# A change to a kernel

A Trainium2 kernel in raw Bass. Each change is traced through the code before it is run; then its result is given, and at the end why.

## The inputs

From the reference program:

~~~python
D_MODEL = 1024
BATCH = 1
SEQ = 256
DEPTH = 2
N_A = DEPTH // 2
N_B = DEPTH - N_A
GLA_HEADS = 4
GLA_DK = (D_MODEL // 2) // GLA_HEADS
GLA_DV = D_MODEL // GLA_HEADS
GLA_GATE_RANK = 16
GLA_TAU = 16.0
GLA_CHUNK = 64
GLA_COLS = (GLA_HEADS * GLA_DK, GLA_HEADS * GLA_DK, GLA_HEADS * GLA_DV, GLA_HEADS * GLA_DV, GLA_GATE_RANK)
GLA_SPLITS = list(np.cumsum(GLA_COLS)[:-1].tolist())
GLA_IN = int(sum(GLA_COLS))
DIFF_HEADS = 8
DIFF_DH = 64
DIFF_VD = 2 * DIFF_DH
Q_BLOCK = 128
MLP_HIDDEN = 4 * D_MODEL
NORM_EPS = 1e-6
DEPTH_2 = 1
MEM_LEN = 256
EPS = 1e-6
NEG_INF = -1e30
CONV_DIM = D_MODEL
CONV_KERNEL = 31
SSD_INNER = 2 * D_MODEL
SSD_HEAD_DIM = 64
SSD_HEADS = SSD_INNER // SSD_HEAD_DIM
SSD_GROUPS = 4
SSD_STATE = 128
SSD_CONV = 4
SSD_CHUNK = 128
SSD_XBC = SSD_INNER + 2 * SSD_GROUPS * SSD_STATE
ATTN_HEADS = 16
ATTN_KV_HEADS = 4
ATTN_HEAD_DIM = 64
ATTN_DIM = ATTN_HEADS * ATTN_HEAD_DIM
ATTN_KV_DIM = ATTN_KV_HEADS * ATTN_HEAD_DIM
ATTN_WINDOW = 128
def setup_inputs(seed=0):
    out = dict(first_inputs(seed))
    for name, value in second_inputs(seed + 1).items():
        if name != "x":
            out[name + "_2"] = value
    return out
def setup_inputs(seed=0):
    import zlib
    import numpy as np
    out = dict(_drawn_inputs(seed))
    spreads = {}
    factors = {'a_head_norm': 4.422,
     'kv_norm': 6.182,
     'k_norm': 8.0,
     'b_norm': 8.0,
     'b_q_norm': 8.0,
     'b_lambda': 8.0,
     'b_head_norm': 7.392,
     'rel_table_2': 8.0,
     'norm_mix_2': 8.0,
     'gate_bias_2': 8.0,
     'conv_dw_b_2': 8.0,
     'conv_ln_g_2': 8.0,
     'conv_ln_b_2': 25.029,
     'ssd_conv_b_2': 8.0,
     'ssd_D_2': 64.0,
     'ssd_norm_g_2': 8.0,
     'attn_q_norm_2': 8.0,
     'attn_k_norm_2': 8.0,
     'attn_sinks_2': 33.061,
     'norm_xattn_2': 8.0,
     'norm_mem_2': 8.0,
     'xattn_q_norm_2': 8.0,
     'xattn_k_norm_2': 8.0,
     'norm_mlp_2': 6.603}
    for name, (base, spread) in spreads.items():
        noise = np.random.default_rng([zlib.crc32(name.encode()), seed]).standard_normal(out[name].shape)
        drawn = base * np.exp(spread * noise) if base else spread * noise
        out[name] = __import__('jax').numpy.asarray(drawn.astype(out[name].dtype))
    for name, factor in factors.items():
        out[name] = (out[name] * factor).astype(out[name].dtype)
    return out
~~~

## The kernel

This version passes the check below. Parts that the changes do not touch are left out, as marked.

~~~python
from contextlib import ExitStack
import numpy as np
import concourse.bass as bass
from concourse import mybir
F32 = mybir.dt.float32
F32R = mybir.dt.float32r
BF16 = mybir.dt.bfloat16
ALU = mybir.AluOpType
ACT = mybir.ActivationFunctionType
AX = mybir.AxisListType
P = 128
D = 1024
T = 256
KC = D // P
NT = T // P
EPS = 1e-6
NEG = -1e30
GLA_HEADS, GLA_RANK, GLA_TAU = 4, 16, 16.0
DIFF_HEADS, DIFF_DH = 8, 64
# ... lines 20 to 25 stand in the diff
HID_GROUPS = 4
BAND = 3 * P
XZ = [("xbc", n // 5 * 3 + n % 5 // 2) if n % 5 % 2 == 0 else ("z", n // 5 * 2 + n % 5 // 2) for n in range(40)]
def taps_of(chunks):
    pairs = [chunks[i:i + 2] for i in range(0, len(chunks), 2)]
    return [(i, k) for pair in pairs for k in range(TAPS) for i in pair]
DVE_TAPS, POOL_TAPS = taps_of([6, 7]), taps_of([0, 1, 2, 3, 4, 5])
PAIR_ADDS = TAPS - 1
DOWN = [[(k, n) for k in (j // 2 * 2, j // 2 * 2 + 1) for n in range(j % 2 * 4, j % 2 * 4 + 4)] for j in range(4)]
DOWN += [[(k, n) for n in (2 * p, 2 * p + 1) for k in range(4, 8)] for p in range(4)]
DIFF_OUT = [[(k, n) for k in (j // 2 * 2, j // 2 * 2 + 1) for n in range(j % 2 * 4, j % 2 * 4 + 4)] for j in range(6)]
# ... lines 37 to 51 left out
HI_SLOTS = 4
BANKS = 4
# ... lines 54 to 65 left out
PARAMS = [
# ... lines 67 to 70 left out
    ("xq_norm", 2), ("xk_norm", 2), ("norm_mlp2", 8), ("dt_bias", SSD_HEADS), ("A_log", SSD_HEADS),
    ("sinks", SWA_HEADS), ("b_lambda", 4 * DIFF_DH), ("w_z", KC * GLA_RANK), ("w_dt", KC * SSD_HEADS),
# ... lines 73 to 78 left out
CONSTS = [("ident", P), ("bones", P), ("upto", P), ("after", P), ("oh", BAND)]
CCOL, NCON = {}, 0
for _name, _width in CONSTS:
    CCOL[_name] = NCON
# ... lines 83 to 86 left out
def program(nc, w_d, par_d, con_d, gm_d, x_d, mem_d, band_d, out_d):
    ctx = ExitStack()
    with ctx:
        def sb(name, shape, dt=F32):
            return ctx.enter_context(nc.sbuf_tensor(name, shape, dt))
        def sem(name):
            return ctx.enter_context(nc.semaphore(name))
        raw = sb("raw", [P, RING, 2, D])
        w_hi = sb("w_hi", [P, HI_SLOTS, KC, P], F32R)
        w_lo = sb("w_lo", [P, HI_SLOTS, KC, P], BF16)
        H = sb("H", [P, KC, T])
        par = sb("par", [P, NPAR])
        con = sb("con", [P, NCON])
        ones = sb("ones", [P, P])
        ident_b = sb("ident_b", [P, P], BF16)
        later_b = sb("later_b", [P, P], BF16)
        eps = sb("eps", [P, 1])
        one = sb("one", [P, 1])
        sumsq = sb("sumsq", [P, T])
        sqtmp = sb("sqtmp", [P, T])
        lnt = sb("lnt", [P, 2, T])
        lnt_tok = sb("lnt_tok", [P, NT])
        rstd = sb("rstd", [P, T])
        rstd_mem = sb("rstd_mem", [P, T])
        rtok = sb("rtok", [P, NT])
        rtok_mem = sb("rtok_mem", [P, NT])
        hn_sqb = sb("hn_sqb", [P, 2, T])
        hn_rb = sb("hn_rb", [P, 2, T])
        gains = sb("gains", [P, 16])
        ARENA = 20480
        arena = sb("arena", [P, ARENA])
        ps = ctx.enter_context(nc.psum_tensor("ps", [P, 8, 512], F32))
        class XSet:
            def __init__(self, name):
                self.both = sb(name + "_both", [P, KC, 2, T], F32R)
                self.hi, self.lo = self.both[:, :, 0], self.both[:, :, 1]
                self.bf = sb(name + "_bf", [P, KC, T], BF16)
# ... lines 124 to 127 left out
        def ccol(name, rows=P, n=P):
            return con[0:rows, CCOL[name]:CCOL[name] + n]
        ident, bones, upto_m, after_m = ccol("ident"), ccol("bones"), ccol("upto"), ccol("after")
        class Cut:
            def __init__(self, at=0):
                self.at = at
            def __call__(self, *shape, rows=P):
                n = int(np.prod(shape))
                a = arena[0:rows, self.at:self.at + n]
# ... lines 137 to 148 left out
        g_v = cut(NT, D)
        g_gate = cut(KC, T)
        g_la = cut(NT, 512)
        g_lt = cut(NT, 512)
        decayed_at = cut.at
        g_ke = cut(2, (LEVELS + 1) * P)
        g_qe = cut(2, (LEVELS + 1) * P)
        g_kx, g_qx = cut(GLA_HEADS, P), cut(GLA_HEADS, P)
        g_sm = cut((LEVELS + 1) * P)
        g_att = cut(GLA_HEADS, 3, P)
        g_z = cut(T, rows=GLA_RANK + 1 + 15)
        small_hi, small_lo = sb("small_hi", [P, KC * SSD_HEADS], F32R), sb("small_lo", [P, KC * SSD_HEADS], BF16)
# ... lines 161 to 166 stand in the diff
        g_ro = cut(2, T)
        cut = Cut()
        m_relu, m_sq = cut(2, T), cut(2, T)
        cut = Cut(1024)
        d_k, d_q = cut(DIFF_HEADS, T), cut(DIFF_HEADS, T)
        d_v = cut(NT, D)
        d_p = cut(2, 2, T)
        d_a0 = cut(2, T)
        d_a = cut(2, T)
        d_at = cut(2, T)
# ... lines 177 to 182 left out
        w_row = cut(BAND, rows=SWA_HEADS)
        cut = Cut(0)
        s_small = cut(12, NT * SSD_HEADS)
# ... lines 186 to 198 left out
        s_xd = cut(2, NT, 512)
# ... lines 200 to 209 left out
        w_v = cut(NT, 256)
# ... lines 211 to 219 left out
        x_v = cut(NT, D)
# ... lines 221 to 235 left out
        set_done, bf_set, pad_set = sem("set_done"), sem("bf_set"), sem("pad_set")
        sq_step = sem("sq_step")
        stat_mm, ln_done, rstd_done = sem("stat_mm"), sem("ln_done"), sem("rstd_done")
        sq_done = sem("sq_done")
        hn_sq, hn_mm, hn_ln, hn_r, hn_out = [sem("hn_" + n) for n in ("sq", "mm", "ln", "r", "out")]
        out_done = sem("out_done")
        band_set, band_mm, band_out, band_in = sem("band_set"), sem("band_mm"), sem("band_out"), [sem("band_in0"), sem("band_in1")]
        dve_step = sem("dve_step")
        act_step = sem("act_step")
        ga = {n: sem("g_" + n) for n in ("z", "zs", "logit", "abs", "sp", "la", "d", "e", "qk", "s", "m", "silu",
                                         "c", "x", "o", "sq", "og", "n", "r", "on")}
# ... lines 247 to 253 stand in the diff
        xa = {n: sem("x_" + n) for n in ("sq", "mm", "r", "out", "s", "max", "p", "n", "t", "pt", "o")}
        block = ctx.enter_context(nc.Block())
        def stat_rstd():
            return ps[:, 6, 0:T]
        def stat_tok():
            return ps[:, 6, T:T + NT]
        def down_sums(n):
            return ps[:, 4 + n // 2, n % 2 * T:(n % 2 + 1) * T]
        def down_pair(p):
            return ps[:, 4 + p, :].rearrange("p (n t) -> p n t", n=2)
# ... lines 264 to 267 left out
        def diff_sums(n):
            return gate_sums(n)
        def gla_out(h):
            return ps[:, (2, 2, 4, 6)[h], :]
        def gla_sums(h):
            return ps[:, (3, 3, 5, 7)[h], 0:T]
        def head_sums_at(k):
            return ps[:, 2 if DIFF_HEADS <= k < 2 * DIFF_HEADS or k >= HN_Q else 4 + k % 2, 0:T]
        def diff_scores_at():
            return ps[:, DIFF_BANK:DIFF_BANK + 2, :]
        def diff_norm_at(h):
# ... lines 279 to 284 stand in the diff
            return ps[:, 6, i % 2 * T:(i % 2 + 1) * T]
        def swa_scores_at():
            return ps[:, SWA_BANK:SWA_BANK + 2, :]
        @block.sync
        def _(sp):
            sp.dma_start(pcol("a_norm", 0, KC), par_d[:, 0:KC]).then_inc(norm_in, 16)
            for half in range(2):
                sp.dma_start(H[:, 4 * half:4 * half + 4], x_d[:, 4 * half:4 * half + 4]).then_inc(in_done[half], 16)
            for s in range(RING):
                sp.dma_start(raw[:, s].rearrange("p a b -> p (a b)"), w_d[s]).then_inc(slab_in[s], 16)
                if s == 0:
                    sp.dma_start(par[:, KC:], par_d[:, KC:]).then_inc(par_done, 16)
                if s == 1:
                    sp.dma_start(con[:], con_d).then_inc(con_done, 16)
# ... lines 299 to 311 left out
        def _(pe):
# ... lines 313 to 334 left out
            def opening_chunk(c, j, X, build, evicted):
                s, bank, late = j % HI_SLOTS, j % BANKS, (6, 7)
# ... lines 337 to 352 left out
                products(late)
                rests(late).then_inc(gemm_done, 1)
            def token_half(c, X, build, banks=BANKS):
                t = c % 2
                first, bank = c - t, c % banks
                s = slice(first % HI_SLOTS, first % HI_SLOTS + 2)
                at = slice(t * P, (t + 1) * P)
# ... lines 360 to 393 left out
            def stats(nu, row, tok):
# ... lines 395 to 399 left out
                if tok:
                    for t in range(NT):
# ... lines 402 to 438 left out
            for k in range(KC):
                at = slice(k * GLA_RANK, k * GLA_RANK + P)
# ... lines 441 to 443 left out
            for k in range(KC):
                at = slice(k * GLA_RANK, k * GLA_RANK + P)
# ... lines 446 to 450 left out
            for t in range(NT):
# ... lines 452 to 454 left out
            def decays(u):
                h, t = u // 2, u % 2
                if u == 0:
                    pe.wait_ge(mask_done, 16)
                    pe.wait_ge(ga["la"], NT)
# ... lines 460 to 465 left out
            def scores(u):
# ... lines 467 to 471 left out
                at = slice(t * P, (t + 1) * P)
# ... lines 473 to 488 left out
            def attend(h):
# ... lines 490 to 496 left out
                for half in range(2):
                    f = slice(h * T + half * P, h * T + (half + 1) * P)
# ... lines 499 to 503 left out
            def head_norm(h):
                pe.wait_ge(ga["sq"], h + 1)
# ... lines 506 to 552 left out
            mm(ps[0:SWA_HEADS, 7, 0:BAND], par[0:33, PCOL["rel"]:PCOL["rel"] + SWA_HEADS], con[0:33, CCOL["oh"]:CCOL["oh"] + BAND],
# ... lines 554 to 563 left out
            def diff_scores(u):
# ... lines 565 to 569 left out
                for c in range(2):
                    rows = slice(64 * c, 64 * c + 64)
                    mm(s[:, c, 0:(t + 1) * P], d_q[rows, h, t * P:(t + 1) * P], d_k[rows, h, 0:(t + 1) * P],
# ... lines 573 to 576 left out
            def diff_norm(h):
                pe.wait_ge(da["sq"], h + 1)
                mm(diff_norm_at(h), ones[:], d_sq[:, h % 2], start=True, stop=True).then_inc(da["n"], 1)
            def out_squares(j):
# ... lines 581 to 584 left out
                for i, part in enumerate(parts):
                    for a, (k, n) in enumerate(part, len(part) * i):
                        pe.wait_ge(XB.lo_done, KC * XB_DO + k + 1)
                        mm(diff_sums(n), w_hi[:, s, a], XB.hi[:, k], start=k == 0 and n % 2 == 0, stop=False)
                        mm(diff_sums(n), w_hi[:, s, a], XB.lo[:, k], start=False, stop=False)
                    pe.wait_ge(lo_done, c + 1)
                    for a, (k, n) in enumerate(part, len(part) * i):
                        pe.wait_ge(XB.bf_done, KC * XB_DO + k + 1)
                        last = mm(diff_sums(n), w_lo[:, s, a], XB.bf[:, k], start=False, stop=k == KC - 1 and n % 2 == 1)
                    if i + 1 < len(parts):
                        last.then_inc(da["half"], 1)
# ... lines 596 to 602 stand in the diff
                h, t = u // 2, u % 2
                if u + 1 < 2 * DIFF_HEADS:
                    diff_scores(u + 1)
                b = 6 + h % 2
                pe.wait_ge(da["a"], u + 1)
                if u:
                    pe.wait_ge(da["at"], u)
                if t == 0 and h >= 2:
                    pe.wait_ge(da["on"], h - 1)
                for k in range(t + 1):
                    last = nc.tensor.transpose(ps[:, b, k * P:(k + 1) * P], d_a[:, u % 2, k * P:(k + 1) * P], ident)
# ... lines 614 to 636 left out
            for k in range(KC):
                mm(ps[0:SSD_HEADS, 4, 0:T], dt_hi[:, k], XA.hi[:, k], start=k == 0, stop=False)
                mm(ps[0:SSD_HEADS, 4, 0:T], dt_hi[:, k], XA.lo[:, k], start=False, stop=False)
            for k in range(KC):
                last = mm(ps[0:SSD_HEADS, 4, 0:T], dt_lo[:, k], XA.bf[:, k], start=False, stop=k == KC - 1)
# ... lines 642 to 645 left out
            for t in range(NT):
                last = nc.tensor.transpose(ps[:, 5, t * SSD_HEADS:(t + 1) * SSD_HEADS], dt_rows[:, t * P:(t + 1) * P],
                                           ident[0:SSD_HEADS, 0:SSD_HEADS])
            last.then_inc(sa["dt"], 1)
            chunks(C_CONV + 3, 5, XA, None)
            for c0, n in ((C_CONV + 8, 1), (C_XZ, 4)):
                with pe.Fori(0, n) as r:
                    for j in range(8):
                        chunk(c0 + 8 * r + j, c0 + j, XA, None)
            chunks(C_XZ + 32, 4, XA, None)
            pe.wait_ge(sa["da"], 1)
            da_m = s_small[:, 6]
# ... lines 658 to 663 stand in the diff
            pe.wait_ge(ca["add"], len(POOL_TAPS) // 2 // TAPS * PAIR_ADDS)
            for k in range(KC):
                last = mm(ps[:, 5, 0:T], ones[:], c_out[:, k], start=k == 0, stop=k == KC - 1)
            last.then_inc(ca["mean"], 1)
            chunks(C_XZ + 36, 2, XA, None)
            pe.wait_ge(ca["sq"], 1)
            for k in range(KC):
                last = mm(ps[:, 5, T:2 * T], ones[:], c_in[:, k, 0:T], start=k == 0, stop=k == KC - 1)
            last.then_inc(ca["var"], 1)
            chunks(C_XZ + 38, 2, XA, None)
            def ssd_group(g, c0):
# ... lines 675 to 691 left out
                for t in range(NT):
                    if g or t:
                        pe.wait_ge(sa["xd"], 3 * g + 2 * t)
                    if g and t == 0:
                        pe.wait_ge(sa["r"], g)
                    for k in range(4):
                        last = nc.tensor.transpose(ps[:, 4, k * P:(k + 1) * P], s_xbc[:, 4 * g + k, t * P:(t + 1) * P], ident)
                    last.then_inc(sa["x"], 1)
                    if g:
                        fill(1 + t)
                def quad(q, t):
                    n = (2 * g + q) * NT + t
                    if n:
# ... lines 705 to 711 stand in the diff
                    last.then_inc(sa["c"], 1)
                for q in range(2):
                    for t in range(NT):
                        quad(q, t)
                        fill(3 + 2 * q + t)
                        n = (2 * g + q) * NT + t
                        pe.wait_ge(sa["sc"], n + 1)
                        pe.wait_ge(sa["xd"], 3 * g + 3)
                        if n >= 2 and t == 0:
                            pe.wait_ge(sa["yd"], 2 * (2 * g + q))
                        for i in range(4):
                            half = slice(64 * (i % 2), 64 * (i % 2) + 64)
                            ch = i // 2
                            last = mm(ps[half, 6, ch * T + t * P:ch * T + (t + 1) * P],
                                      s_xd[:, g % 2, t, (4 * q + i) * 64:(4 * q + i + 1) * 64], s_sc[:, n % 2, i * P:(i + 1) * P],
                                      start=True, stop=True)
                        if t == 1:
                            for ch in range(2):
                                cc = 2 * q + ch
# ... lines 731 to 738 stand in the diff
                    n = 4 * g + k
                    pe.wait_ge(sa["sq"], n + 1)
# ... lines 741 to 746 stand in the diff
            ssd_group(2, C_YB0)
            ssd_group(3, C_YB0)
            pe.wait_ge(bank_free, C_YB1)
            chunks(C_YB1, 8, XB, XB_SSD + 1)
            pe.wait_ge(bank_free, C_SWA)
            def pair_sums(k):
                pe.wait_ge(xa["sq"], k + 1)
                if k >= 2:
                    pe.wait_ge(xa["r"], k - 1)
                if 0 < k < X_HEADS:
# ... lines 757 to 778 left out
            for g in range(SWA_KV):
                for i in range(2):
                    last = mm(ps[64 * i:64 * i + 64, 6 + g // 2, g % 2 * T:(g % 2 + 1) * T], ident[:, 64 * (g % 2):64 * (g % 2) + 64],
                              w_k2[:, g // 2], start=True, stop=True)
            last.then_inc(wa["dup"], 1)
            def swa_scores(u):
# ... lines 785 to 790 left out
                for i in range(2):
                    rows = slice(64 * i, 64 * i + 64)
                    last = mm(swa_scores_at()[:, i, 0:(t + 1) * P], w_q[rows, p, t * P:(t + 1) * P], w_kd[rows, p // 2, 0:(t + 1) * P],
# ... lines 794 to 796 left out
            for u in range(2 * SWA_PAIRS):
# ... lines 798 to 803 left out
                for i in range(2):
                    for k in range(t + 1):
                        last = nc.tensor.transpose(ps[:, 6, (2 * i + k) * P:(2 * i + k + 1) * P], w_p[:, u % 2, i, k * P:(k + 1) * P], ident)
# ... lines 807 to 811 left out
                for i in range(2):
                    half = slice(64 * i, 64 * i + 64)
# ... lines 814 to 830 left out
            def x_scores(h):
# ... lines 832 to 835 left out
                for t in range(NT):
# ... lines 837 to 841 left out
            for h in range(X_HEADS):
# ... lines 843 to 847 left out
                for k in range(2):
                    for t in range(NT):
                        last = nc.tensor.transpose(ps[:, 6, k * T + t * P:k * T + (t + 1) * P], x_p[:, h % 2, t, k * P:(k + 1) * P], ident)
# ... lines 851 to 855 left out
                for half in range(2):
                    f = slice(h * T + half * P, h * T + (half + 1) * P)
# ... lines 858 to 863 left out
        def _(act):
            A = nc.scalar.activation
# ... lines 866 to 868 left out
            def done(ins):
                ins.then_inc(act_step, 1)
                step[0] += 1
                act.wait_ge(act_step, step[0])
            def cut_hi(c, j):
# ... lines 874 to 882 left out
                nc.scalar.copy(w_hi[:, j % HI_SLOTS].rearrange("p k n -> p (k n)"),
                               raw[:, j // 2 % RING, j % 2]).then_inc(hi_done, 1)
            def operand(X, build, k, src, gain=None):
                if gain is None:
                    nc.scalar.copy(X.hi[:, k], src).then_inc(X.hi_done, 1)
                    nc.scalar.copy(X.bf[:, k], src).then_inc(X.bf_done, 1)
# ... lines 889 to 891 left out
            def rms(nu, to, to_tok=None):
                act.wait_ge(stat_mm, nu + 1)
                if to_tok is not None:
                    A(lnt_tok[:], stat_tok(), ACT.Ln, bias=eps[:, 0:1], scale=1.0 / D)
                done(A(lnt[:, 0], stat_rstd(), ACT.Ln, bias=eps[:, 0:1], scale=1.0 / D))
# ... lines 897 to 904 left out
            def head_rstd(k):
                act.wait_ge(hn_mm, k + 1)
                A(lnt[:, k % 2], head_sums_at(k), ACT.Ln, bias=eps[:, 0:1], scale=1.0 / 64).then_inc(hn_ln, 1)
# ... lines 908 to 910 left out
                A(hn_rb[:, k % 2], lnt[:, k % 2], ACT.Exp, scale=-0.5).then_inc(hn_r, 1)
# ... lines 912 to 951 left out
            for k in range(KC):
                act.wait_ge(in_done[k // 4], 16)
                A(XA.hi[:, k], H[:, k], ACT.Copy, scale=pcol("a_norm", k)).then_inc(XA.hi_done, 1)
            for c in range(2):
                cut_hi(c, c)
            for k in range(KC):
                A(XA.bf[:, k], H[:, k], ACT.Copy, scale=pcol("a_norm", k)).then_inc(XA.bf_done, 1)
            cut_hi(2, 2)
            act.wait_ge(par_done, 16)
            nc.scalar.copy(z_hi, pcol("w_z", 0, Z_COLS)).then_inc(split_hi, 1)
# ... lines 962 to 967 stand in the diff
                    act.wait_ge(set_done, 1)
                    rms(0, rstd, rtok)
            for t in range(NT):
                act.wait_ge(ga["logit"], t + 1)
                done(A(g_lt[:, t], ps[:, 4 + t, :], ACT.Abs))
                done(A(g_lt[:, t], g_lt[:, t], ACT.Exp, scale=-1.0))
                A(g_lt[:, t], g_lt[:, t], ACT.Ln, bias=one[:, 0:1]).then_inc(ga["sp"], 1)
            def value(c):
                t, at = c % 2, (c - C_GV) // 2 * T
                if c == C_GV:
# ... lines 978 to 984 left out
            def cross_copy(h):
                act.wait_ge(ga["c"], h + 1)
                nc.scalar.copy(g_att[:, h, 2], ps[:, 3, T:T + P]).then_inc(ga["x"], 1)
            def out_sq(h):
# ... lines 989 to 991 left out
                A(g_sq.rearrange("p a b -> p (a b)"), gla_out(h), ACT.Square).then_inc(ga["sq"], 1)
            def out_rstd(h):
                act.wait_ge(ga["n"], h + 1)
                done(A(lnt[:, h % 2], gla_sums(h), ACT.Ln, bias=eps[:, 0:1], scale=1.0 / 256))
                if h >= 2:
                    act.wait_ge(ga["on"], h - 1)
                A(g_ro[:, h % 2], lnt[:, h % 2], ACT.Exp, scale=-0.5).then_inc(ga["r"], 1)
            def out_operand(h):
                act.wait_ge(ga["on"], h + 1)
# ... lines 1001 to 1057 left out
            nc.scalar.copy(w_row, ps[0:SWA_HEADS, 7, 0:BAND]).then_inc(band_set, 1)
            act.wait_ge(band_set, 1)
            act.dma_start(band_d.rearrange("p h b -> h p b"), w_row.unsqueeze(1).to_broadcast([SWA_HEADS, P, BAND])).then_inc(band_out, 16)
# ... lines 1061 to 1084 left out
            def diff_sq(i):
# ... lines 1086 to 1088 left out
                A(d_sq[:, i % 2], ps[:, 6 + i % 2, T:2 * T], ACT.Square).then_inc(da["sq"], 1)
            def diff_rstd(i):
                act.wait_ge(da["n"], i + 1)
                done(A(d_ln[:, i % 2], diff_norm_at(i), ACT.Ln, bias=eps[:, 0:1], scale=1.0 / P))
                if i >= 2:
                    act.wait_ge(da["on"], i - 1)
                A(d_ro[:, i % 2], d_ln[:, i % 2], ACT.Exp, scale=-0.5).then_inc(da["r"], 1)
            def diff_operand(i):
                act.wait_ge(da["on"], i + 1)
                act.wait_ge(gemm_done, C_DVQ + Q_AT[-1] + 1)
                operand(XB, XB_DO, i, d_on[:, i])
            def diff_exp(u):
# ... lines 1101 to 1104 left out
                for c in range(2):
                    ins = A(d_p[:, u % 2, c, 0:(t + 1) * P], diff_scores_at()[:, c, 0:(t + 1) * P], ACT.Exp,
                            bias=d_st[:, u % 2, c:c + 1], accum_out=d_st[:, u % 2, 2 + c:3 + c])
                ins.then_inc(da["p"], 1)
# ... lines 1109 to 1112 left out
            for u in range(2 * DIFF_HEADS):
# ... lines 1114 to 1117 left out
                nc.scalar.copy(d_at[:, u % 2, 0:(t + 1) * P], ps[:, 6 + h % 2, 0:(t + 1) * P]).then_inc(da["at"], 1)
# ... lines 1119 to 1143 left out
            nc.scalar.copy(dt_hi.rearrange("p k h -> p (k h)"), pcol("w_dt", 0, KC * SSD_HEADS)).then_inc(split_hi, 1)
# ... lines 1145 to 1152 left out
            A(s_small[:, 4, 0:SSD_HEADS], pcol("A_log", 0, SSD_HEADS), ACT.Exp)
            A(s_small[:, 3], s_small[:, 2], ACT.Ln, bias=one[:, 0:1]).then_inc(sa["dta"], 1)
            products = iter(POOL_TAPS)
            def conv_products(n):
                for _ in range(n):
# ... lines 1158 to 1162 left out
                    if k == 0:
                        A(c_out[:, i], c_in[:, i, 0:T], ACT.Identity, bias=pcol("conv_b", i), scale=w).then_inc(ca["prod"], 1)
# ... lines 1165 to 1180 left out
            def xbc_silu(n):
                act.wait_ge(sa["tap"], SSD_TAPS * (n + 1))
                A(s_xbc[:, n], s_tap[:, n % 2], ACT.Silu, bias=pcol("ssd_conv_b", n)).then_inc(sa["silu"], 1)
            def xz_silu(n):
                which, i = XZ[n]
                if which == "xbc":
                    xbc_silu(i)
                else:
                    act.wait_ge(bank_free, C_XZ + n + 1)
                    A(s_z[:, i], s_z[:, i], ACT.Silu).then_inc(sa["z"], 1)
            def xz(n0, n1):
                for n in range(n0, n1):
                    cut_hi(C_XZ + n + AHEAD, C_XZ + n + AHEAD)
                    if n >= 2:
# ... lines 1195 to 1204 stand in the diff
            done(A(lnt[:, 0], ps[:, 5, T:2 * T], ACT.Ln, bias=eps[:, 0:1], scale=1.0 / D))
            A(lnt[:, 1], lnt[:, 0], ACT.Exp, scale=-0.5).then_inc(ca["r"], 1)
            xz(39, 40)
            xz_silu(38)
            xz_silu(39)
            act.wait_ge(sa["bias"], 1)
            A(s_small[:, 9, 0:SSD_HEADS], s_small[:, 8, 0:SSD_HEADS], ACT.Exp).then_inc(sa["dte"], 1)
            cut_hi(C_YA + AHEAD, C_YA + AHEAD)
            act.wait_ge(ca["norm"], 1)
            for k in range(KC):
                A(c_out[:, k], c_out[:, k], ACT.Silu, bias=pcol("ln_b", k), scale=pcol("ln_g", k)).then_inc(ca["silu"], 1)
# ... lines 1216 to 1220 left out
            def gate_sigmoid(branch, n, x):
                A(x[:, n], x[:, n], ACT.Sigmoid, bias=pcol("gate_bias", KC * branch + n)).then_inc(gate_done, 1)
# ... lines 1223 to 1227 left out
            def ssd_group(g, c0):
# ... lines 1229 to 1235 left out
                for i in range(3):
# ... lines 1237 to 1240 left out
                    ins = nc.scalar.copy(s_cb[:, i], ps[:, 7, i * P:(i + 1) * P])
                ins.then_inc(sa["cbs"], 1)
                for i in range(3):
                    fill(i)
                for q in range(2):
                    for t in range(NT):
                        n = (2 * g + q) * NT + t
                        act.wait_ge(sa["c"], n + 1)
                        if n >= 2:
                            act.wait_ge(sa["sc"], n - 1)
                        for i in range(4):
                            h = t * SSD_HEADS + 8 * g + 4 * q + i
                            ins = A(s_e[:, n % 2, i * P:(i + 1) * P], ps[:, 5, i * P:(i + 1) * P], ACT.Exp, bias=s_small[:, 7, h:h + 1])
                        ins.then_inc(sa["e"], 1)
# ... lines 1255 to 1258 left out
                    if 2 * g + q:
                        act.wait_ge(sa["yd"], 2 * (2 * g + q))
                    for ch in range(2):
                        ins = A(s_eb[:, ch], ps[:, 3, ch * P:(ch + 1) * P], ACT.Exp)
                    ins.then_inc(sa["eb"], 1)
                    for ch in range(2):
                        n = 4 * g + 2 * q + ch
                        act.wait_ge(sa["yd"], n + 1)
                        if n >= 2:
                            act.wait_ge(sa["n"], n - 1)
                        A(s_sq[:, n % 2], s_xbc[:, n], ACT.Square).then_inc(sa["sq"], 1)
                act.wait_ge(sa["n"], 4 * g + 4)
                done(A(lnt[:, 0], ps[:, 4, 0:T], ACT.Ln, bias=eps[:, 0:1], scale=1.0 / 512))
                if g:
                    act.wait_ge(sa["on"], 4 * g)
                A(s_rg[:], lnt[:, 0], ACT.Exp, scale=-0.5).then_inc(sa["r"], 1)
            def ssd_operand(half, used):
                act.wait_ge(gemm_done, used)
                for k in range(KC):
                    act.wait_ge(sa["on"], KC * half + k + 1)
# ... lines 1279 to 1290 left out
            def pair_sq(k, c, src):
# ... lines 1292 to 1294 left out
                A(x_sq[:, k % 2].rearrange("p a b -> p (a b)"), src.rearrange("p a b -> p (a b)"), ACT.Square).then_inc(xa["sq"], 1)
            def pair_rstd(k):
                act.wait_ge(xa["mm"], k + 1)
                done(A(lnt[:, k % 2], pair_sums_at(k), ACT.Ln, bias=eps[:, 0:1], scale=1.0 / 256))
# ... lines 1299 to 1327 left out
            nc.scalar.copy(w_kd.rearrange("p a b -> p (a b)"), ps[:, 6:8, :].rearrange("p a b -> p (a b)")).then_inc(wa["kd"], 1)
            def swa_exp(u):
                t = u % 2
                act.wait_ge(wa["m"], u + 1)
                for i in range(2):
                    w = w_p[:, u % 2, i, 0:(t + 1) * P]
                    A(w, w, ACT.Exp, bias=w_st[:, u % 2, 2 + i:3 + i],
                      accum_out=w_st[:, u % 2, 4 + i:5 + i])
                A(w_st[:, u % 2, 8:10], w_st[:, u % 2, 6:8], ACT.Exp).then_inc(wa["p"], 1)
            def swa_out(p):
                act.wait_ge(wa["o"], p + 1)
                nc.scalar.copy(w_o[:, p], ps[:, OUT_BANKS[p % 2], 0:T]).then_inc(wa["out"], 1)
            swa_exp(0)
            for u in range(2 * SWA_PAIRS):
# ... lines 1342 to 1345 left out
                for i in range(2):
                    ins = nc.scalar.copy(w_pt[:, u % 2, i, 0:(t + 1) * P], ps[:, 6, 2 * i * P:(2 * i + t + 1) * P])
                ins.then_inc(wa["pt"], 1)
# ... lines 1349 to 1387 left out
            def x_exp(h):
# ... lines 1389 to 1391 left out
                for t in range(NT):
                    ins = A(x_p[:, h % 2, t], ps[:, 4 + h % 2, t * T:(t + 1) * T], ACT.Exp, bias=x_st[:, h % 2, t:t + 1],
                            accum_out=x_st[:, h % 2, 2 + t:3 + t])
                ins.then_inc(xa["p"], 1)
            x_exp(0)
            for h in range(X_HEADS):
# ... lines 1398 to 1402 left out
                nc.scalar.copy(x_pt[:, h % 2].rearrange("p a b -> p (a b)"), ps[:, 6, :]).then_inc(xa["pt"], 1)
# ... lines 1404 to 1413 left out
        def _(dve):
            V = nc.vector
            TT, TS, STT = V.tensor_tensor, V.tensor_scalar, V.scalar_tensor_tensor
            step = [0]
            def done(ins):
                ins.then_inc(dve_step, 1)
                step[0] += 1
                dve.wait_ge(dve_step, step[0])
            def cut_lo(c, j):
# ... lines 1423 to 1425 left out
                TT(w_lo[:, j % HI_SLOTS].rearrange("p k n -> p (k n)"), raw[:, j // 2 % RING, j % 2],
                   w_hi[:, j % HI_SLOTS].rearrange("p k n -> p (k n)").bitcast(F32), ALU.subtract).then_inc(lo_done, 1)
# ... lines 1428 to 1430 left out
            def operand_lo(X, n, k, src, gain=None):
                dve.wait_ge(X.hi_done, n)
                hi = X.hi[:, k].bitcast(F32)
                if gain is None:
                    TT(X.lo[:, k], src, hi, ALU.subtract).then_inc(X.lo_done, 1)
                else:
                    STT(X.lo[:, k], src, gain, hi, ALU.mult, ALU.subtract).then_inc(X.lo_done, 1)
            def scaled(c, j, to, banks=BANKS):
                TT(to, got(c, j, banks), rstd[:], ALU.mult).then_inc(bank_free, 1)
# ... lines 1440 to 1448 left out
            def residual(c0, X, build, gain):
                for n in range(8):
                    c = c0 + n
                    cut_lo(c + AHEAD, c + AHEAD)
                    TT(H[:, n], got(c, c), H[:, n], ALU.add).then_inc(bank_free, 1)
# ... lines 1454 to 1456 left out
            def head_out(k, x, gain):
                dve.wait_ge(hn_r, k + 1)
                STT(x, x, gain, hn_rb[:, k % 2], ALU.mult, ALU.mult).then_inc(hn_out, 1)
# ... lines 1460 to 1462 left out
            def add_pair(pair, sums):
                h = H[:, 2 * pair:2 * pair + 2]
                TT(h, sums, h, ALU.add).then_inc(bank_free, 2)
# ... lines 1466 to 1468 left out
            def last_squares(nu):
                done(TT(hn_sqb[:], H[:, 6:8], H[:, 6:8], ALU.mult))
                done(TT(hn_sqb[:, 0], hn_sqb[:, 0], hn_sqb[:, 1], ALU.add))
                dve.wait_ge(sq_step, (2 * KC - 1) * nu + POOL_SQUARES)
                TT(sumsq[:], sumsq[:], hn_sqb[:, 0], ALU.add).then_inc(sq_step, 2 * KC - 1 - POOL_SQUARES)
# ... lines 1474 to 1515 left out
            TT(z_lo, pcol("w_z", 0, Z_COLS), z_hi.bitcast(F32), ALU.subtract).then_inc(split_lo, 1)
            for n in range(8):
# ... lines 1518 to 1524 left out
                if n == 4:
                    dve.wait_ge(ga["z"], 1)
                    dve.wait_ge(ga["zs"], 1)
                    TT(g_z[0:GLA_RANK], ps[0:GLA_RANK, 7, 0:T], rstd[0:GLA_RANK], ALU.mult).then_inc(ga["zs"], 1)
            for t in range(NT):
                dve.wait_ge(ga["sp"], t + 1)
                STT(g_la[:, t], ps[:, 4 + t, :], 0.0, g_lt[:, t], ALU.min, ALU.subtract).then_inc(ga["la"], 1)
            dve.wait_ge(mask_done, 16)
            def decayed(u):
                h, t = u // 2, u % 2
                at = slice(t * P, (t + 1) * P)
# ... lines 1536 to 1541 left out
                TT(qe[:, lo:lo + LEVELS], e[:, lo:lo + LEVELS], q.to_broadcast([P, LEVELS, P]), ALU.mult)
                if t == 0:
                    TT(g_kx[:, h], e[:, 0], g_k[:, h, at], ALU.mult)
                else:
                    TT(g_qx[:, h], e[:, LEVELS], g_q[:, h, at], ALU.mult)
                TT(e[:, lo:lo + LEVELS], e[:, lo:lo + LEVELS], k.to_broadcast([P, LEVELS, P]), ALU.mult).then_inc(ga["qk"], 1)
            def merge(u):
# ... lines 1549 to 1552 left out
                done(TT(g_sm, ps[:, 6:8, :].rearrange("p a b -> p (a b)"), g_pairs, ALU.mult))
                V.tensor_reduce(g_att[:, h, t], g_sm.rearrange("p (l i) -> p i l", i=P), AX.X, ALU.add).then_inc(ga["m"], 1)
            def gated(h):
                dve.wait_ge(ga["sq"], h + 1)
# ... lines 1557 to 1560 left out
                TT(g_og[:, h % 2], gla_out(h).rearrange("p (a t) -> p a t", a=2), g_gate[:, 2 * h:2 * h + 2], ALU.mult).then_inc(ga["og"], 1)
# ... lines 1562 to 1588 left out
            TT(g_og[:, 1], g_og[:, 1], g_ro[:, 1].unsqueeze(1).to_broadcast([P, 2, T]), ALU.mult).then_inc(ga["on"], 1)
# ... lines 1590 to 1608 left out
            done(TT(d_lp, lp[:, :, 0], lp[:, :, 1], ALU.mult))
# ... lines 1610 to 1635 left out
            done(TT(d_lam[:, 4:5], d_lam[:, 3:4], d_lam[:, 2:3], ALU.subtract))
# ... lines 1637 to 1642 left out
            def diff_head(h):
                dve.wait_ge(da["r"], h + 1)
                STT(d_on[:, h], ps[:, 6 + h % 2, T:2 * T], gains[:, 3:4], d_ro[:, h % 2], ALU.mult, ALU.mult).then_inc(da["on"], 1)
# ... lines 1646 to 1697 left out
            TT(dt_lo.rearrange("p k h -> p (k h)"), pcol("w_dt", 0, KC * SSD_HEADS),
               dt_hi.rearrange("p k h -> p (k h)").bitcast(F32), ALU.subtract).then_inc(split_lo, 1)
# ... lines 1700 to 1716 left out
            def conv_in(i):
                dve.wait_ge(ca["sig"], i + 1)
                TT(c_in[:, i, TAPS - 1:], c_in[:, i, TAPS - 1:], c_tmp[:, i % 2], ALU.mult).then_inc(ca["in"], 1)
            for n in range(16):
# ... lines 1721 to 1728 left out
                if n == 0:
                    dve.wait_ge(sa["dtf"], 1)
                    TT(dt_rows, ps[0:SSD_HEADS, 4, 0:T], rstd[0:SSD_HEADS], ALU.mult).then_inc(sa["dts"], 1)
                if n == 1:
                    dve.wait_ge(sa["dt"], 1)
                    for t in range(NT):
                        at = slice(t * SSD_HEADS, (t + 1) * SSD_HEADS)
                        ins = TT(s_small[:, 0, at], ps[:, 5, at], pcol("dt_bias", 0, SSD_HEADS), ALU.add)
                    ins.then_inc(sa["dtx"], 1)
                if n == 2:
                    dve.wait_ge(sa["dta"], 1)
                    done(STT(s_small[:, 5], s_small[:, 0], 0.0, s_small[:, 3], ALU.max, ALU.add))
                    for t in range(NT):
                        at = slice(t * SSD_HEADS, (t + 1) * SSD_HEADS)
                        ins = STT(s_small[:, 6, at], s_small[:, 5, at], -1.0, s_small[:, 4, 0:SSD_HEADS], ALU.mult, ALU.mult)
                    ins.then_inc(sa["da"], 1)
# ... lines 1745 to 1747 left out
            def xz(n0, n1):
                for n in range(n0, n1):
# ... lines 1750 to 1754 left out
                    else:
                        if i >= 2:
                            dve.wait_ge(sa["silu"], i - 1)
                        TT(s_pad[:, i % 2, SSD_TAPS - 1:], got(c, c), rstd[:], ALU.mult).then_inc(bank_free, 1)
# ... lines 1759 to 1767 left out
                                STT(to, x, w, ssd_tap_sums(i), ALU.mult, ALU.add).then_inc(sa["tap"], 1)
                                if k < SSD_TAPS - 1:
                                    conv_taps(1)
                    if which == "z":
                        conv_taps(2)
            xz(0, 36)
            dve.wait_ge(sa["cs"], 1)
            done(TS(s_small[:, 7], ps[:, 4, 128:128 + NT * SSD_HEADS], -1.0, None, ALU.mult))
            TT(s_small[:, 8, 0:SSD_HEADS], ps[:, 4, 256:256 + SSD_HEADS], s_small[:, 7, 0:SSD_HEADS], ALU.add).then_inc(sa["bias"], 1)
            dve.wait_ge(ca["mean"], 1)
# ... lines 1778 to 1784 stand in the diff
                    scaled(C_YA + m - 1, C_YA + m - 1, merged[:, m - 1], 2)
            dve.wait_ge(ca["r"], 1)
            dve.wait_ge(ca["xc"], 1)
            TT(c_out, c_out, lnt[:, 1].unsqueeze(1).to_broadcast([P, KC, T]), ALU.mult).then_inc(ca["norm"], 1)
            for k in range(KC):
                if k % 3 == 0:
                    ya_fill(k // 3)
                operand_lo(XB, KC * XB_CONV + k + 1, k, c_out[:, k])
            sums = [0]
            def into_merged(c, n, gate, first, banks=BANKS):
                if first:
                    TT(merged[:, n], got(c, c, banks), gate, ALU.mult).then_inc(bank_free, 1)
                else:
                    TT(hn_sqb[:, n % 2], got(c, c, banks), gate, ALU.mult).then_inc(bank_free, 1)
                    dve.wait_ge(bank_free, c + 1)
                    TT(merged[:, n], merged[:, n], hn_sqb[:, n % 2], ALU.add).then_inc(merged_done, 1)
# ... lines 1801 to 1809 left out
            def ssd_group(g, c0):
# ... lines 1811 to 1817 left out
                def heads(x, by):
                    return x.rearrange("p (h d) -> p h d", h=8), by.unsqueeze(2).to_broadcast([P, 8, 64])
                fill(0)
                for t in range(NT):
                    dve.wait_ge(sa["x"], NT * g + t + 1)
                    at = t * SSD_HEADS + 8 * g
                    x, by = heads(ps[:, 4, :], s_small[:, 5, at:at + 8])
                    TT(s_xd[:, g % 2, t].rearrange("p (h d) -> p h d", h=8), x, by, ALU.mult).then_inc(sa["xd"], 1)
                    if t == 0:
# ... lines 1827 to 1829 left out
                        TT(s_xd2[:, g % 2].rearrange("p (h d) -> p h d", h=8), x, by, ALU.mult).then_inc(sa["xd"], 1)
                    fill(1 + t)
                for q in range(2):
                    qq = 2 * g + q
                    for t in range(NT):
                        n = qq * NT + t
# ... lines 1836 to 1839 left out
                        TT(s_sc[:, n % 2].rearrange("p (h l) -> p h l", h=4), s_e[:, n % 2].rearrange("p (h l) -> p h l", h=4),
                           s_cb[:, t].unsqueeze(1).to_broadcast([P, 4, P]), ALU.mult).then_inc(sa["sc"], 1)
                        fill(3 + 2 * q + t)
                    dve.wait_ge(sa["y"], qq + 1)
                    dve.wait_ge(sa["eb"], qq + 1)
                    for ch in range(2):
                        n = 4 * g + 2 * q + ch
                        STT(s_xbc[:, n], s_xbc[:, n], pcol("ssd_D", n), ps[:, 6, ch * T:(ch + 1) * T], ALU.mult, ALU.add)
                        ins = TT(s_off[:, ch], ps[:, 2, ch * P:(ch + 1) * P], s_eb[:, ch], ALU.mult)
                    done(ins)
                    for ch in range(2):
                        n = 4 * g + 2 * q + ch
                        ins = TT(s_xbc[:, n, P:T], s_xbc[:, n, P:T], s_off[:, ch], ALU.add)
                    done(ins)
                    dve.wait_ge(sa["z"], 16)
                    for ch in range(2):
                        n = 4 * g + 2 * q + ch
                        TT(s_xbc[:, n], s_xbc[:, n], s_z[:, n], ALU.mult).then_inc(sa["yd"], 1)
                fill(7)
                dve.wait_ge(sa["r"], g + 1)
                for k in range(4):
                    n = 4 * g + k
                    STT(s_xbc[:, n], s_xbc[:, n], pcol("ssd_norm", n), s_rg[:], ALU.mult, ALU.mult).then_inc(sa["on"], 1)
# ... lines 1863 to 1881 left out
            def s_chunk(m):
# ... lines 1883 to 1893 left out
                elif m < S_XV:
                    dve.wait_ge(rstd_done, 6)
                    TT(x_k[:, m - S_XK], got(c, c, 2), rstd_mem[:], ALU.mult).then_inc(bank_free, 1)
# ... lines 1897 to 1910 left out
            def swa_max(u):
# ... lines 1912 to 1922 left out
                done(TT(st[:, 0:2], st[:, 0:2], pcol("sinks", 2 * p, 2), ALU.max))
                done(TS(st[:, 2:4], st[:, 0:2], -1.0, None, ALU.mult))
                TT(st[:, 6:8], st[:, 2:4], pcol("sinks", 2 * p, 2), ALU.add).then_inc(wa["m"], 1)
            def swa_weights(u):
                st = w_st[:, u % 2]
                dve.wait_ge(wa["p"], u + 1)
                done(TT(st[:, 10:12], st[:, 4:6], st[:, 8:10], ALU.add))
                done(V.reciprocal(st[:, 12:14], st[:, 10:12]))
                for i in range(2):
                    x = w_p[:, u % 2, i, 0:(u % 2 + 1) * P]
                    ins = TS(x, x, st[:, 12 + i:13 + i], None, ALU.mult)
                ins.then_inc(wa["r"], 1)
# ... lines 1935 to 1973 left out
            for h in range(X_HEADS):
# ... lines 1975 to 1979 left out
                for t in range(NT):
                    ins = TS(x_p[:, h % 2, t], x_p[:, h % 2, t], st[:, 4 + t:5 + t], None, ALU.mult)
                ins.then_inc(xa["n"], 1)
# ... lines 1983 to 1988 left out
        def _(pool):
# ... lines 1990 to 2038 left out
            for h in range(GLA_HEADS - 1):
                pool.wait_ge(ga["og"], h + 1)
                pool.wait_ge(ga["r"], h + 1)
                G.tensor_tensor(g_og[:, h % 2], g_og[:, h % 2], g_ro[:, h % 2].unsqueeze(1).to_broadcast([P, 2, T]),
                                ALU.mult).then_inc(ga["on"], 1)
# ... lines 2044 to 2064 left out
            pool.wait_ge(sa["on"], 4 * SSD_GROUPS)
            pool.dma_start(x_mem, mem_d).then_inc(mem_in, 16)
            def bias(u):
# ... lines 2068 to 2075 left out
            for u in range(2 * SWA_PAIRS):
                bias(u)
# ... lines 2078 to 2080 left out
def constants():
    i = np.arange(P)
    con = np.zeros((P, NCON), np.float32)
    def put(name, a):
        con[0:a.shape[0], CCOL[name]:CCOL[name] + a.shape[1]] = a
    put("ident", np.eye(P))
# ... lines 2087 to 2108 left out
    return con, np.concatenate(ranges + pairs, 1).astype(np.float32)
# ... lines 2110 to 2115 left out
    def squares(w, orders=DOWN):
# ... lines 2117 to 2144 left out
def parameters(x):
# ... lines 2146 to 2151 left out
    def rows(v):
# ... lines 2153 to 2166 left out
    for name, v in (("dt_bias", x["ssd_dt_bias_2"][0]), ("A_log", x["ssd_A_log_2"][0]), ("sinks", x["attn_sinks_2"][0]),
                    ("b_lambda", x["b_lambda"][0])):
        put(name, rows(v))
# ... lines 2170 to 2172 left out
    put("w_dt", b[:, 7168:7200].reshape(KC, P, SSD_HEADS).transpose(1, 0, 2).reshape(P, -1))
# ... lines 2174 to 2176 left out
def kernel(**inputs):
# ... lines 2178 to 2180 left out
    con, masks = constants()
    arrays = {
        "weights": stream(x),
        "params": parameters(x),
        "consts": con,
# ... lines 2186 to 2196 left out
~~~

## The check

Each version is built for the chip and then run in the instruction-level simulator with its race detector on. The run must end, and the outputs must be finite and agree with the reference within bounds. A version can fail by a data race, a semaphore race, a deadlock, NaN or inf, wrong values, a read of memory that it has not written, or a refusal by the build. The simulator fills memory that was never written with NaN and refuses most reads of bytes that still belong to an earlier tile. The race detector takes semaphore waits and drains, with what follows from them, as order. Queue order serves between TensorE's matmuls and transposes, except in the row-tile case below; on another engine it does not order a compute instruction's write after an earlier compute instruction's read, whatever the distance. It also counts as data races, when nothing orders them, two engines on one PSUM bank and 32-partition quadrant, reads included; two matmuls from different row tiles of one tiling mode into one bank and quadrant; and two Pool instructions in which different Q7 cores both read or both write the same 16 partitions, the cores being counted from each operand's start partition. A wait on an engine's compute instruction covers its earlier compute instructions. Most reads of SBUF or PSUM bytes last written under another tensor's name are refused, padding included.

## Change 1, to the kernel above

~~~diff
--- before.py
+++ after.py
@@ -20,6 +20,7 @@
 LAMBDA_INIT = 0.8 - 0.6 * float(np.exp(-0.3))
 TAPS, SSD_TAPS = 31, 4
 SSD_HEADS, SSD_GROUPS = 32, 4
+ROWS = 3 * SSD_HEADS
 SWA_HEADS, SWA_KV, SWA_DH = 16, 4, 64
 SWA_PAIRS = SWA_HEADS // 2
 X_HEADS = 4
@@ -161,6 +162,8 @@
         z_hi, z_lo = small_hi[:, 0:Z_COLS], small_lo[:, 0:Z_COLS]
         dt_hi, dt_lo = [x[:].rearrange("p (k h) -> p k h", k=KC) for x in (small_hi, small_lo)]
         dt_rows = sqtmp[0:SSD_HEADS]
+        row_parts = sb("row_parts", [ROWS, T], BF16)
+        row_pick = sb("row_pick", [ROWS, SSD_HEADS], BF16)
         x_squares = arena[:, decayed_at:decayed_at + 4 * T].rearrange("p (a b) -> p a b", a=2)
         g_sq = cut(2, T)
         g_og = cut(2, 2, T)
@@ -247,7 +250,7 @@
         da = {n: sem("d_" + n) for n in ("s", "max", "p", "a", "t", "at", "o", "sq", "n", "r", "on", "lam", "lame", "half")}
         ca = {n: sem("c_" + n) for n in ("sig", "in", "tap", "prod", "add", "mean", "xc", "sq", "var", "r", "norm", "silu")}
         sa = {n: sem("s_" + n) for n in ("tap", "silu", "z", "dtf", "dts", "dt", "dtx", "dta", "dte", "da", "cs", "bias", "x", "xd", "cb", "cbs", "c", "e",
-                                         "sc", "y", "yd", "sq", "n", "r", "on", "eb")}
+                                         "sc", "y", "yd", "sq", "n", "r", "on", "eb", "row1", "rest1", "row2", "row3")}
         merged_done = sem("merged_done")
         gate_done = sem("gate_done")
         wa = {n: sem("w_" + n) for n in ("dup", "kd", "s", "ss", "max", "m", "p", "r", "t", "pt", "o", "out")}
@@ -279,6 +282,8 @@
             return ps[:, 6 + h % 2, 0:T]
         def pair_sums_at(k):
             return ps[:, 2 if k < X_HEADS else 4 + k % 2, 0:T]
+        def row_sums():
+            return ps[0:ROWS, 4, :].rearrange("p (a b) -> p a b", a=4)[:, 0:4:3]
         def tap_sums(i):
             return ps[:, 7, i % 2 * T:(i % 2 + 1) * T]
         def ssd_tap_sums(i):
@@ -596,7 +601,7 @@
                 last.then_inc(gemm_done, 1)
             for i in range(DVQ_AHEAD):
                 v_or_q(i)
-            pe.wait_ge(bf_set, 2)
+            pe.wait_ge(bf_set, 3)
             pe.wait_ge(band_set, 1)
             diff_scores(0)
             for u in range(2 * DIFF_HEADS):
@@ -658,6 +663,10 @@
             for t in range(NT):
                 at = slice(t * SSD_HEADS, (t + 1) * SSD_HEADS)
                 mm(ps[:, 4, 128 + t * SSD_HEADS:128 + (t + 1) * SSD_HEADS], upto_m, da_m[:, at], start=True, stop=True)
+            for t in range(NT):
+                for i in range(3):
+                    mm(row_sums()[i * SSD_HEADS:(i + 1) * SSD_HEADS, t], da_m[:, t * SSD_HEADS:(t + 1) * SSD_HEADS], upto_m,
+                       start=True, stop=True)
             last = mm(ps[:, 4, 256:256 + SSD_HEADS], ones[:], da_m[:, 0:SSD_HEADS], start=True, stop=True)
             last.then_inc(sa["cs"], 1)
             pe.wait_ge(ca["tap"], len(DVE_TAPS))
@@ -705,7 +714,7 @@
                         pe.wait_ge(sa["e"], n)
                     for i in range(4):
                         h = 8 * g + 4 * q + i
-                        mm(ps[:, 5, i * P:(i + 1) * P], da_m[:, t * SSD_HEADS + h:t * SSD_HEADS + h + 1].to_broadcast([P, P]), upto_m,
+                        mm(ps[:, 5, i * P:(i + 1) * P], row_pick[:, h:h + 1].to_broadcast([ROWS, P]), row_parts[:, t * P:(t + 1) * P],
                            start=i == 0, stop=False)
                     last = mm(ps[:, 5, :].rearrange("p (h l) -> p h l", h=4), later_b[:], ident_b[:].unsqueeze(1).to_broadcast([P, 4, P]),
                               start=False, stop=True)
@@ -731,8 +740,8 @@
                                 mm(ps[:, 2, ch * P:(ch + 1) * P], s_xd2[:, g % 2, cc * P:(cc + 1) * P], s_cb[:, 2], start=True, stop=True)
                                 h = 8 * g + 2 * cc
                                 for i in range(2):
-                                    col = da_m[:, SSD_HEADS + h + i:SSD_HEADS + h + i + 1].to_broadcast([P, 64])
-                                    last = mm(ps[64 * i:64 * i + 64, 3, ch * P:(ch + 1) * P], col, upto_m, start=True, stop=True)
+                                    last = mm(ps[64 * i:64 * i + 64, 3, ch * P:(ch + 1) * P], row_pick[:, h + i:h + i + 1].to_broadcast([ROWS, 64]),
+                                              row_parts[:, P:T], start=True, stop=True)
                             last.then_inc(sa["y"], 1)
                 fill(7)
                 for k in range(4):
@@ -741,6 +750,7 @@
                     last = mm(ps[:, 4, 0:T], ones[:], s_sq[:, n % 2], start=k == 0, stop=k == 3)
                     last.then_inc(sa["n"], 1)
             pe.wait_ge(sa["bias"], 1)
+            pe.wait_ge(sa["row3"], 1)
             pe.wait_ge(bank_free, C_YA)
             ssd_group(0, C_YA)
             ssd_group(1, C_YA)
@@ -962,6 +972,10 @@
             act.wait_ge(con_done, 16)
             nc.scalar.copy(ident_b[:], ident).then_inc(bf_set, 1)
             A(later_b[:], after_m, ACT.Copy, scale=NEG).then_inc(bf_set, 1)
+            for i in range(3):
+                rows = slice(i * SSD_HEADS, (i + 1) * SSD_HEADS)
+                ins = nc.scalar.copy(row_pick[rows], con[rows, CCOL["ident"] + i * SSD_HEADS:CCOL["ident"] + (i + 1) * SSD_HEADS])
+            ins.then_inc(bf_set, 1)
             for n in range(8):
                 cut_hi(n + AHEAD, n + AHEAD)
                 if n == 0:
@@ -1195,10 +1209,16 @@
                         xz_silu(n - 2)
                     conv_products(4 + (n % 3 == 0))
             xz(0, 37)
+            act.wait_ge(sa["cs"], 1)
+            nc.scalar.copy(row_parts.rearrange("p (t l) -> p t l", t=NT), row_sums()).then_inc(sa["row1"], 1)
             act.wait_ge(ca["xc"], 1)
             for k in range(KC):
                 ins = A(c_in[:, k, 0:T], c_out[:, k], ACT.Square)
             ins.then_inc(ca["sq"], 1)
+            act.wait_ge(sa["rest1"], 1)
+            for rows in (slice(SSD_HEADS, 2 * SSD_HEADS), slice(2 * SSD_HEADS, ROWS)):
+                ins = nc.scalar.copy(row_parts[rows], hn_rb[rows, 0])
+            ins.then_inc(sa["row2"], 1)
             xz(37, 39)
             log_exp()
             act.wait_ge(ca["var"], 1)
@@ -1778,7 +1798,13 @@
             for k in range(KC):
                 ins = STT(c_out[:, k], ps[:, 5, 0:T], -1.0 / D, c_out[:, k], ALU.mult, ALU.add)
             ins.then_inc(ca["xc"], 1)
+            dve.wait_ge(sa["row1"], 1)
+            TT(hn_rb[0:ROWS, 0].rearrange("p (t l) -> p t l", t=NT), row_sums(), row_parts.rearrange("p (t l) -> p t l", t=NT),
+               ALU.subtract).then_inc(sa["rest1"], 1)
             xz(36, 40)
+            dve.wait_ge(sa["row2"], 1)
+            late = slice(2 * SSD_HEADS, ROWS)
+            TT(row_parts[late], hn_rb[late, 0], row_parts[late], ALU.subtract).then_inc(sa["row3"], 1)
             def ya_fill(m):
                 cut_lo(C_YA + m + AHEAD, C_YA + m + AHEAD)
                 if m:
~~~

### Trace

1. Hunks in order.
- `ROWS = 96`.
- New bf16 SBUF tensors `row_parts` [96, 256] and `row_pick` [96, 32].
- Four new semaphores: `row1`, `rest1`, `row2`, `row3`.
- `row_sums()`: partitions 0..95 of bank 4, blocks 0 and 3 of four, so columns 0:128 (t=0) and 384:512 (t=1).
- PE waits `bf_set` 3 instead of 2.
- Six PE matmuls into `row_sums()`, ahead of the one that increments `sa["cs"]`.
- `quad`: operands become `row_pick` and `row_parts`, K=96, bank 5.
- The `t == 1` matmuls into bank 3 take the same new operands.
- PE waits `row3` before `ssd_group(0, C_YA)`.
- ACT writes `row_pick` in three copies and increments `bf_set` once more.
- ACT copies bank 4 to `row_parts` (`row1`), then `hn_rb` to rows 32..95 (`row2`).
- DVE subtracts into `hn_rb[0:96, 0]` (`rest1`), then into `row_parts[64:96]` (`row3`).

2. PE writes in bank 4. Existing outputs: columns 128:160, 160:192 and 256:288. New outputs: 0:128 and 384:512, at partitions 0, 32, 64 for i = 0, 1, 2. The columns are disjoint. lhsT `da_m[:, 32t:32t+32]` is K=128, M=32, rhs `upto_m` N=128, both fp32; the output start partition is the column tile. Every matmul has `start=True, stop=True`, so cleared bits remove no data and nothing accumulates afterwards. All use the full 128 rows, so no two row tiles meet. The earlier reader of columns 0:256 is `TT(dt_rows, ps[0:SSD_HEADS, 4, 0:T], ...)` at n == 0 on DVE; `pe.wait_ge(sa["da"], 1)` waits on a later DVE instruction (n == 2), which covers it.

3. Values. The matmul gives `row_sums[32i+h, t, l] = sum_p da[p, t, h] * upto[p, l]`, the same sum the old broadcast matmul formed. Rows 0..31 of `row_parts` keep bf16(x). Rows 32..63 get bf16(x − hi). Rows 64..95 get bf16((x − hi) − mid). `row_pick[32i+j, h]` is `ident[32i+j, 32i+h]`, 1 where j = h, so column h adds the three parts of head h: about 24 bits. The bank 3 matmul used heads of t=1, and `row_parts[:, P:T]` is t=1. The arithmetic agrees with the old code.

4. `bf_set`. Printed increments: `ident_b`, `later_b`, now the last `row_pick` copy, all on ACT, total 3. PE waits 3 long before `quad`, and a wait on the last copy covers the two earlier ones. `act.wait_ge(con_done, 16)` precedes the reads of `con`. Whether another engine waits on `bf_set` lies in lines left out.

5. Who reads bank 4 after `sa["cs"]` reaches 1? DVE, unchanged:
`dve.wait_ge(sa["cs"], 1)`,
`done(TS(s_small[:, 7], ps[:, 4, 128:128 + NT * SSD_HEADS], ...))`,
`TT(s_small[:, 8, 0:SSD_HEADS], ps[:, 4, 256:256 + SSD_HEADS], ...).then_inc(sa["bias"], 1)`.
Both read 128 partitions, quadrants 0..3. ACT, new:
`act.wait_ge(sa["cs"], 1)`,
`nc.scalar.copy(row_parts..., row_sums())`, quadrants 0..2 of bank 4.
Both engines are released by the same increment. The Trainium skill, "PSUM — Partial Sum Buffer", states that two engines on one bank and quadrant collide even when both only read and even at disjoint columns, and the check counts that as a data race. So an order from one read to the other is needed.

6. Does ACT's copy come after DVE's two reads? It would need a wait on a DVE instruction at or after the `sa["bias"]` increment. ACT's `act.wait_ge(sa["bias"], 1)` stands after `xz_silu(39)`, and `act.wait_ge(ca["xc"], 1)` stands one line after the copy, so both come too late. What remains is `xz(0, 37)`, last trip n = 36:
- `xz_silu(34)`: `XZ[34]` has 34 % 5 = 4, even, so ("xbc", 18 + 2 = 20), and the wait is `sa["tap"] >= 84`. DVE raises that in its own trip n = 34, inside `xz(0, 36)`, before the bank 4 reads.
- `xz_silu(33)` on the trip before: a z chunk, `bank_free >= C_XZ + 34`, DVE trip 33, also earlier.
- `cut_hi(C_XZ + 36 + AHEAD, ...)`: its waits and `AHEAD` are left out. With `HI_SLOTS = 4` the slot being refilled belonged to chunk `C_XZ + 32 + AHEAD`. PE issues `chunks(C_XZ + 36, 2, XA, None)` only after `ca["mean"]`; even chunk 36 reuses bank 0 of chunk 32 (`BANKS = 4`), freed in DVE trip 32. No printed line ties it to DVE work after `xz(0, 36)`.
- `conv_products(5)`: waits left out; `POOL_TAPS` pair it with the Pool adds.
On the printed lines nothing from DVE after `xz(0, 36)` reaches ACT ahead of the copy.

7. Does DVE's read come after ACT's copy? `dve.wait_ge(sa["row1"], 1)` is placed after the `ca["xc"]` block, that is after both bank 4 reads. The waits ahead of those reads include `sa["cs"]` and, in `xz(0, 36)`, `sa["silu"] >= i - 1`, at most 19, raised in ACT's `xz(0, 37)` before the copy; those of `cut_lo` are left out. Neither direction is ordered: ACT's read of bank 4, quadrants 0..2, and DVE's `TS` and `TT` on the same bank and quadrants are concurrent for the detector, whatever the timing.

8. Remaining DVE and ACT steps. The `rest1` subtraction reads bank 4 after `row1`, so it follows ACT's copy. It has one PSUM input and one SBUF input, both from partition 0. ACT's copies at partitions 32 and 64 wait `rest1`, which also covers DVE's read of the `row_parts` rows being overwritten; ACT's own first write is ordered through `row1` then `rest1`. The last `TT` waits `row2`, has both SBUF inputs at partition 64, and is in place element by element. `hn_rb` was last used in the head norms; the later users follow the SSD phase.

9. Deadlock? ACT raises `ca["sq"]` before waiting `rest1`. DVE raises `rest1` before `xz(36, 40)` and needs only `row1`. `row1` needs `cs` and ACT's `xz(0, 37)`, which by step 6 depends on DVE trips up to 34. DVE waits `row2` after `xz(36, 40)`, and ACT raises it before `xz(37, 39)`. PE waits `row3` after `chunks(C_XZ + 38, 2, ...)`. The chain has no cycle. The bank 4 transposes in `ssd_group` follow `row3`, which covers the `rest1` read.

10. Build and space. The new tensors add 512 + 64 bytes per partition; the total cannot be formed from the printed lines. The new matmuls pair bf16 with bf16, start at partition 0, and broadcast lhsT along the free dimension as the old ones did in fp32. Four more semaphores are added; the full count is left out.

11. Weighing. Values, counts and waits on `row1` to `row3` hold. The one fault found is in steps 5 to 7: ACT's copy out of `row_sums()` and DVE's two reads for `s_small[:, 7]` and `s_small[:, 8]` share bank 4 with only the common `sa["cs"]` wait ahead of them. An unseen wait in `cut_hi` or `conv_products` could close it, and a build refusal for space is possible but not shown. The forecast is a PSUM bank conflict reported as a data race.

Verdict before the run: it fails with a data race (chance of passing: 14 in 100).

### Result

The version failed with a data race.

~~~text
PsumBankConflict: PSUM bank conflict (core 0): DVE READ(ps) and the earlier Activation READ(ps) both use PSUM bank 4, partitions 0-31, and nothing orders them: the earlier instruction is Activation instruction #923 and engine DVE is only synchronized with Activation instructions through #919.
Prior Instruction I-13575 : ACT TensorCopy wait:S[s_cs]>=1 out=[dt.bfloat16@row_parts_set:[[256, 96], [1, 256]]] in=[dt.float32@ps_set+2048:[[4096, 96], [384, 2], [1, 128]]]  update:S[s_row1]++1
Current Instruction I-16818 : DVE TensorScalarPtr wait:S[s_cs]>=1 out=[dt.float32@arena_set+448:[[20480, 128], [1, 64]]] in=[dt.float32@ps_set+2176:[[4096, 128], [1, 64]], -1] op0=AluOpType.mult reverse0=False op1=AluOpType.bypass reverse1=False apply_transpose=False is_tensor_scalar_addr=False is_scalar_tensor_tensor=False is_tensor_tensor_scan=False negate_second_output=False  update:S[dve_step]++1
~~~

## Trying a fix

Steps 5 to 7 found it: ACT's `row_sums()` copy (#923) and DVE's `TS` for `s_small[:, 7]` share bank 4, partitions 0-31; DVE's ordering reaches only #919. ACT should wait `sa["bias"]`, whose `TT` follows both DVE reads and already follows `sa["cs"]`.

~~~diff
--- before.py
+++ after.py
@@ -1210,5 +1210,5 @@
                     conv_products(4 + (n % 3 == 0))
             xz(0, 37)
-            act.wait_ge(sa["cs"], 1)
+            act.wait_ge(sa["bias"], 1)
             nc.scalar.copy(row_parts.rearrange("p (t l) -> p t l", t=NT), row_sums()).then_inc(sa["row1"], 1)
             act.wait_ge(ca["xc"], 1)
~~~

ACT's copy now follows both DVE reads, and through them the PE writes. No cycle is added: the very next ACT wait, `ca["xc"]`, already needs DVE past `sa["bias"]`. No semaphore or space is added. Remaining risks are faults the first report hid: left-out uses of `hn_rb`, or how the matmuls over 96 rows share banks 3 and 5 with others. A pass is likely. Chance of passing: 85 in 100.

The patched version passed the check.

The run confirms that waiting on `sa["bias"]` closes the conflict; the patched version was not run on a chip. It cures the fault and keeps the whole change. The try says that the `TT` of `sa["bias"]` follows both DVE reads; that `TT` is itself the second of them, and the wait covers the earlier `TS` as well. It gives up the freedom to copy before DVE's two reads. On the printed lines, moving `dve.wait_ge(sa["row1"], 1)` ahead of those reads would serve too. The doubts over `hn_rb` and banks 3 and 5 did not come true.

## Why change 1 failed

The deciding rule is stated by the check and by the Trainium skill, "PSUM — Partial Sum Buffer": two engines may not use one bank and quadrant at once, reads included. Before the change no printed ACT line read bank 4 at this point, so DVE's reads needed only PE's increment ahead of them.

By that page a chip would be harmed when the reads overlap: `PSUM_COLLISION`, status 1004, and mostly wrong data for the readers (not run on a chip).

The trace in hindsight. Steps 5 to 7 decided it. Step 7 holds a false count, its `sa["silu"]` "at most 19": the last xbc trip below 36 is `XZ[35]` = ("xbc", 21), so the wait reaches 20. ACT raises that at `xz_silu(32)`, before the copy, so the finding stands. Step 6 left open the waits of `cut_hi` and `conv_products`; the message shows that they gave no order. Its "bank 0" for chunk 36 rests on the value of `C_XZ`, which is left out; the printed lines show only that chunks 32 and 36 share a bank. Step 9 says that DVE needs only `row1` to raise `rest1`; it also passes the waits on `sa["cs"]` and `ca["mean"]` first, and the patched version shows that this closes no cycle. Step 10's bf16 pairing and broadcast hold for the rewritten matmuls into banks 5 and 3, not for the six new ones into `row_sums()`, which are fp32 without a broadcast, as step 2 says. The patched version settles the space and semaphore doubts of step 10.

To carry over. When a change adds a second engine's read of a PSUM bank and quadrant behind the same producer semaphore as an existing reader, check that waits order one reader after the other, directly or through other instructions; disjoint columns in one bank and quadrant give no protection.
